# A change to a kernel

A Trainium2 kernel in raw Bass. Each change is traced through the code before it is run; then its result is given, and at the end why.

## The inputs

From the reference program:

~~~python
D_MODEL = 1024
BATCH = 1
SEQ = 128
DEPTH = 2
DEC_BATCH = 1
DEC_SEQ = 1024
PAST_LEN = 128
GRID_W = 64
CHUNK = 64
EPS = 1e-6
HEAD_DIM = 64
D_MIX = D_MODEL
HG_W = D_MIX // 4
SSD_W = D_MIX // 2
RET_W = D_MIX - HG_W - SSD_W
HG_HEADS = HG_W // HEAD_DIM
HG_DK = HEAD_DIM
HG_DV = HEAD_DIM
SSD_HEADS = SSD_W // HEAD_DIM
SSD_P = HEAD_DIM
SSD_N = 64
SSD_GROUPS = 2
SSD_CONV = 3
SSD_CONV_CH = SSD_W + 2 * SSD_GROUPS * SSD_N
RET_HEADS = RET_W // HEAD_DIM
RET_DK = HEAD_DIM
RET_DV = HEAD_DIM
RET_BWD_OFFSET = 0.5
ROPE_BASE = 10000.0
HG_COLS = 5 * HG_W
SSD_COLS = SSD_W + SSD_CONV_CH + 2 * SSD_HEADS
RET_COLS = 4 * RET_W
D_IN = HG_COLS + SSD_COLS + RET_COLS
N_EXPERTS = 16
EC_CAPACITY_FACTOR = 2
D_EXPERT = 512
kernel_name = "hybrid_diffusion_ctx_prefix_step"
_drawn_inputs = setup_inputs
def setup_inputs(seed: int = 0) -> dict:
    key = jax.random.key(seed)
    ks = iter(jax.random.split(key, 32))
    f32 = jnp.float32
    def nrm(shape, scale):
        return jax.random.normal(next(ks), shape, f32) * scale
    L, D = DEPTH, D_MODEL
    dt0 = jnp.exp(jax.random.uniform(next(ks), (L, 2, SSD_HEADS), f32, math.log(1e-3), math.log(1e-1)))
    a0 = jax.random.uniform(next(ks), (L, 2, SSD_HEADS), f32, 1.0, 16.0)
    return {
        "x_prompt": nrm((BATCH, SEQ, D), 1.0),
        "x_sample": nrm((DEC_BATCH, DEC_SEQ, D), 1.0),
        "state_hgrn": nrm((DEC_BATCH, L, 2, HG_HEADS, HG_DK, HG_DV), 0.5),
        "state_ssd": nrm((DEC_BATCH, L, 2, SSD_HEADS, SSD_N, SSD_P), 0.5),
        "state_ret": nrm((DEC_BATCH, L, 2, RET_HEADS, RET_DK, RET_DV), 0.5),
        "c": nrm((DEC_BATCH, D), 1.0),
        "c_ctx": nrm((D,), 1.0),
        "norm1_g": 1.0 + nrm((L, D), 0.02),
        "norm2_g": 1.0 + nrm((L, D), 0.02),
        "final_g": 1.0 + nrm((D,), 0.02),
        "w_ada": nrm((L, D, 6 * D), D ** -0.5),
        "b_ada": nrm((L, 6 * D), 0.02),
        "w_in": nrm((L, D, D_IN), D ** -0.5),
        "w_out": nrm((L, D_MIX, D), D_MIX ** -0.5),
        "hg_lb": nrm((L, 2, HG_W), 1.0),
        "hg_norm_g": 1.0 + nrm((L, HG_W), 0.02),
        "ssd_conv_w": nrm((L, SSD_CONV, SSD_CONV_CH), SSD_CONV ** -0.5),
        "ssd_conv_b": nrm((L, SSD_CONV_CH), 0.02),
        "ssd_dt_bias": dt0 + jnp.log(-jnp.expm1(-dt0)),
        "ssd_a_log": jnp.log(a0),
        "ssd_d": 1.0 + nrm((L, SSD_HEADS), 0.1),
        "ssd_norm_g": 1.0 + nrm((L, SSD_W), 0.02),
        "ret_norm_g": 1.0 + nrm((L, RET_W), 0.02),
        "w_router": nrm((L, D, N_EXPERTS), D ** -0.5),
        "w_gate": nrm((L, N_EXPERTS, D, D_EXPERT), D ** -0.5),
        "w_up": nrm((L, N_EXPERTS, D, D_EXPERT), D ** -0.5),
        "w_down": nrm((L, N_EXPERTS, D_EXPERT, D), D_EXPERT ** -0.5),
    }
def setup_inputs(seed=0):
    import zlib
    import numpy as np
    out = dict(_drawn_inputs(seed))
    spreads = {}
    factors = {'state_hgrn': 8.0,
     'state_ret': 2.705,
     'final_g': 7.878,
     'hg_norm_g': 13.807,
     'ssd_norm_g': 8.226,
     'ret_norm_g': 14.285,
     'norm2_g': 2.903}
    for name, (base, spread) in spreads.items():
        noise = np.random.default_rng([zlib.crc32(name.encode()), seed]).standard_normal(out[name].shape)
        drawn = base * np.exp(spread * noise) if base else spread * noise
        out[name] = jnp.asarray(drawn.astype(out[name].dtype))
    for name, factor in factors.items():
        out[name] = (out[name] * factor).astype(out[name].dtype)
    return out
~~~

## The kernel

This version passes the check below. Parts that the changes do not touch are left out, as marked.

~~~python
import math
from contextlib import ExitStack
import numpy as np
import concourse.bass as bass
from concourse import mybir
F32 = mybir.dt.float32
U8 = mybir.dt.uint8
U32 = mybir.dt.uint32
ALU = mybir.AluOpType
ACT = mybir.ActivationFunctionType
AX = mybir.AxisListType.X
P = 128
# ... lines 13 to 29 left out
NL = 7
# ... lines 31 to 47 left out
def shape_constants():
# ... lines 49 to 55 left out
    masks = np.zeros((P, NL, P), np.float32)
    for lev in range(NL):
        half = P >> (lev + 1)
        mid = t // (2 * half) * 2 * half + half
        masks[:, lev] = (r // (2 * half) == t // (2 * half)) & ((r < mid) != (t < mid))
    for d in range(2):
        for h in range(4):
            lg = math.log1p(-(2.0 ** (-5.0 - 0.5 * d - h)))
            c[:, C_RM + h * P:C_RM + (h + 1) * P] += np.exp(lg * np.abs(t - r)) * ((r <= t) if d == 0 else (r >= t))
            rows = slice(64 * (h % 2), 64 * (h % 2) + 64)
            o = C_RQ + (d * 2 + h // 2) * P
            c[rows, o:o + P] = np.exp(lg * (t + 1 if d == 0 else P - t))
            c[:, C_RK + d * 4 + h] = np.exp(lg * (127 - i if d == 0 else i))
            c[rows, C_RT + d * 2 + h // 2] = np.exp(lg * P)
# ... lines 70 to 80 left out
    return c.astype(np.float32), masks.reshape(P, NL * P)
# ... lines 82 to 84 left out
    def by(self, n, i=None):
        return n * self.k + ((i - self.k if i is not None else 0) + self.start)
    def before(self, n):
        return n * self.k + (1 - self.k)
def trunk(nc, x_prompt, x_sample, state_hgrn, state_ssd, state_ret, c, c_ctx, norm1_g, norm2_g, final_g,
# ... lines 90 to 93 left out
    with ctx:
# ... lines 95 to 104 left out
        lev_mask = sb("lev_mask", [P, NL, P], U8)
# ... lines 106 to 129 left out
        work = sb("work", [P, WORK])
        def carve(start=0):
            at = [start]
            def take(*shape):
                n = int(np.prod(shape))
                assert at[0] + n <= WORK, (at[0], n, WORK)
                v = work[:, at[0]:at[0] + n]
                at[0] += n
                if len(shape) > 1:
                    names = "abcd"[:len(shape)]
                    v = v.rearrange(f"p ({' '.join(names)}) -> p {' '.join(names)}", **dict(zip(names, shape)))
                return v
            return take
        bank = ctx.enter_context(nc.psum_tensor("bank", [P, 8, 512], F32))
        signals, sem = {}, {}
        def by(name, n, i=None):
            return signals[name].by(n, i)
        def before(name, n):
            return signals[name].before(n)
        W_BLOCKS = {"A": [(W_Q, 512)], "B": [(W_F, 512)], "G": [(W_G, 256), (W_DT, 16)], "U": [(W_X, 768)],
                    "V": [(W_RV, 256), (W_RG, 256)], "Z": [(W_Z, 512)], "K": [(W_RQ, 512)]}
        p_w, W_SEM = {}, {}
        take = carve()
        for tag in "ABG":
            p_w[tag] = take(DC, sum(w for _, w in W_BLOCKS[tag]))
        take_late = carve()
        for tag in "ZK":
            p_w[tag] = take_late(DC, 512)
        spare = take_late(DC * (512 + 512 + 272) - 2 * DC * 512)
        for tag in "UV":
            p_w[tag] = take(DC, sum(w for _, w in W_BLOCKS[tag]))
        W_END = DC * (512 + 512 + 272 + 768 + 512)
        slots_f = take(8, NT + 1, HD)
        slots_b = take(8, NT + 1, HD)
        st_f = slots_f.rearrange("p b s v -> p s b v")
        st_b = slots_b.rearrange("p b s v -> p s b v")
        S_END = W_END + 2 * 8 * (NT + 1) * HD
        gate_row = work[:, WORK - 4 * D:WORK].rearrange("p (a b c) -> p a b c", a=2, b=2)
        take = carve(DC * (512 + 512 + 272 + 768))
        a_slab = [take(DC, D) for _ in range(2)]
        a_rows = take(P)
        a_lb = take(DEPTH, 512)
        a_mask = take(NL * P)
        a_lbt = take(4, 512)
        a_lbs = take(DEPTH, 2, 512)
        a_row = take(2 * D)[0:2, :]
        take = carve(W_END)
        p_x = take(D)
        p_xn = take(D)
        h_q = take(2 * P)
# ... lines 180 to 185 stand in the diff
        h_ah = take(4, P)
        h_qe = take(2, 2 * P)
        h_sq = take(256)
        h_sg = take(256)
        take = carve(S_END)
        h_in = [take(4 * 128 * 3) for _ in range(2)]
        H_Q, H_V, H_F, H_K = 0, 256, 512, 1024
        h_tot = [take(3, 2 * P >> i) for i in range(NL + 1)]
        p_h = [take(DC, P) for _ in range(2)]
        p_slab = take(DC, M_STEP)
        p_row = [take(M_STEP) for _ in range(2)]
        h_gate = take(256)
        h_lb = carve(WORK - 1024)(2, 512)
        z_h2 = spare[:, 0:2 * D].rearrange("p (i c t) -> p i c t", i=2, c=DC)
        take = carve(S_END)
        z_h = [z_h2[:, 0], z_h2[:, 1], take(DC, P)]
        l_u = [take(UC, P + 2) for _ in range(2)]
        l_c = take(UC, P)
        l_in = take(512)
        l_r1 = take(512)
        l_r2 = take(512)
        l_rot = take(512)
        l_rqk = take(4, P)
        l_rkb = take(512)
        l_ar = take(4, P)
        l_bc = take(2, 2, P)
        l_pr = take(2, 8, P)
        l_at = take(2, 8, P)
        l_tm = take(5, P)
        l_v1 = take(2, 512)
        l_v2 = take(2, 512)
        l_sk = take(512)
        l_o = take(768)
        l_gate = take(768)
        l_rv = take(256)
        l_qe = take(5, P)
        l_s = l_at.rearrange("p d h t -> p (d h t)")[:, 0:4 * NT * 16].rearrange("p (i t h) -> p i t h", i=4, t=NT)
        take = carve()
        r_w = take(DC, D)
        take = carve(S_END)
        gain_row = take(D)
        r_st = take(2, 8, HD)
        r_o = take(D)
        r_qe = take(9, P)
        r_g = take(D)
        r_gg = take(D)
        r_x = take(D)
        r_t = take(2, 512)
# ... lines 234 to 237 left out
        take = carve(DC * D)
# ... lines 239 to 245 left out
        take = carve()
# ... lines 247 to 253 left out
        e_sg = take(FC, CAP_S + CAP_P)
        e_h = take(FC, CAP_S + CAP_P)
        e_y = take(D)
        e_yp = take(D)
        e_yt = take(DC, CAP_S + CAP_P)
        k_t = take(4, P)
        k_idx = take(2, NE)
        k_val = take(2, NE)
        e_i = take(2)
        e_g = take(2)
        k_m8 = take(8)
        k_i8 = take(8)
        k_j = take(2)
        k_red = take(NT)
        take = carve()
        f_g = take(D)
        f_x = take(2, D)
        f_y = take(2, D)
        f_junk = take(D)
        tick = ctx.enter_context(nc.semaphore("tick"))
        phase_end = ctx.enter_context(nc.semaphore("phase_end"))
        NPH = 6
        def barrier(eng, l, ph):
            eng.drain().then_inc(phase_end, 1)
            eng.wait_ge(phase_end, (l * NPH + ph) * 5)
            eng.sem_inc(tick, 1)
        class Link:
            def __init__(self, eng, name, n):
                self.eng, self.name, self.n, self.i = eng, name, n, 0
            def __call__(self, ins, last=False):
                self.i += 1
                ins.then_inc(sem[self.name], 1)
                if last:
                    assert self.i == signals[self.name].k, (self.name, self.i)
                else:
                    self.eng.wait_ge(sem[self.name], by(self.name, self.n, self.i))
                return ins
            def hold(self, ins):
                self(ins)
                self.eng.sem_inc(tick, 1)
        COUNTS = {
            "a_rows_in": 144, "gain_in": 48, "a_slab0_in": 16, "a_slab1_in": 16, "a_used": 2, "m_in": 32, "m_used": 2, "m_row": 2, "a_vecT": 1, "a_vecs": 2,
# ... lines 296 to 302 stand in the diff
            "l_cv": 4, "l_silu": 1, "l_rope": 4, "l_rkb": 1, "l_v": 2, "l_prf": 1, "l_T": 2, "l_ev3": 1,
            "l_ev4": 2, "l_BC": 2, "l_ar": 2, "l_pe": 1, "l_at": 2, "l_oS": 1, "l_oeR": 1, "l_oeS": 1,
            "l_dS": 4, "l_incA": 1, "l_incD": 2, "l_qe": 1, "l_qc": 1, "l_st": 48,
            "s_in": 128, "s_init": 1, "s_fs": 14, "s_bs": 14, "s_out": 128, "r_w_in": 16, "s_zero": 1,
            "r_in": 48, "r_x_in": 16, "r_st": 1, "r_gg": 1, "r_i1": 1, "r_i2": 1, "r_o": 8, "r_sq": 1,
            "r_red": 2, "r_var": 1, "r_rs": 1, "r_y": 2, "r_yT": 2, "r_yt": 2, "r_out": 2, "r_gy": 2, "r_x1": 1,
            "r_ss": 1, "r_rv2": 1, "r_rs2": 1, "r_xn": 1, "r_xT": 2, "r_ht": 1, "r_lg": 1, "r_lgc": 1,
            "r_xst": 16, "r_nst": 16,
            "k_mx": 3, "k_e": 1, "k_soft": 3, "k_aT": 1, "k_at": 1, "k_r": 3, "k_done": 1, "k_T": 1,
            "e_w0": 32, "e_w1": 32, "e_d0": 16, "e_d1": 16, "e_ic": 1, "e_jc": 1, "e_gc": 1, "e_xg": 32, "e_xT": 3, "e_xtd": 2,
            "e_xta": 1, "e_gu": 4, "e_sg": 4, "e_h": 4, "e_dn": 3, "e_yt": 3, "e_bk": 3, "e_y": 3, "e_sc": 16, "e_scp": 16,
        }
        for group in ("A", "BG", "U", "V", "ZK"):
            for tag in group:
                W_SEM[tag] = f"w_{group}"
            COUNTS[f"w_{group}"] = 16 * sum(len(W_BLOCKS[tag]) for tag in group)
        SWDGE = ("e_xg", "e_sc", "e_scp")
        for name, k in COUNTS.items():
            signals[name] = Signal(k, int(name not in SWDGE))
            sem[name] = ctx.enter_context(nc.semaphore(name))
        const_in, lb_in, cond_in, x_init = (
            ctx.enter_context(nc.semaphore(x)) for x in ("const_in", "lb_in", "cond_in", "x_init"))
        dve_once, act_once, pool_once, primed = (
            ctx.enter_context(nc.semaphore(x)) for x in ("dve_once", "act_once", "pool_once", "primed"))
        def row_bc(v, n):
            return v.rearrange("(a n) -> a n", a=1).broadcast_to([P, n])
        def rows(h):
            return slice(64 * (h % 2), 64 * (h % 2) + 64)
        def halves(v, level, second):
            half = P >> (level + 1)
# ... lines 333 to 340 stand in the diff
            return bass.AP(v.tensor, v.offset + 1, [list(v.ap[0]), [2, m // 2], [m - 1, 2], [0, half]])
        def tile_rows(t):
            return bass.ds(t * P, P)
        LB_DONE = 12
        block = ctx.enter_context(nc.Block())
        @block.sync
        def _(sp):
            sp.dma_start(cst[:, :], const_f).then_inc(const_in, 16)
            sp.dma_start(a_mask, const_m).then_inc(const_in, 16)
            sp.dma_start(cond[:, :, 0], c_ctx.rearrange("(p c) -> p c", c=DC), allow_slow_non_contiguous=True).then_inc(cond_in, 16)
            sp.dma_start(cond[:, :, 1], c[0].rearrange("(p c) -> p c", c=DC), allow_slow_non_contiguous=True).then_inc(cond_in, 16)
            for l in range(DEPTH):
                sp.dma_start(a_lb[:, l, :], row_bc(hg_lb[l].rearrange("d w -> (d w)"), 512)).then_inc(lb_in, 16)
            sp.wait_ge(primed, 1)
            sp.wait_ge(dve_once, LB_DONE)
            sp.sem_inc(tick, 1)
            for l in range(DEPTH):
                sp.dma_start(lb_d[l], a_lbs[:, l].rearrange("p a b -> p (a b)")).then_inc(lb_in, 16)
            sp.wait_ge(lb_in, 16 * 2 * DEPTH)
            sp.sem_inc(tick, 1)
            def load_x(t, n):
                sp.wait_ge(sem["p_xn"], before("p_xn", n))
                sp.sem_inc(tick, 1)
                sp.dma_start(p_x, x_d[tile_rows(t), :]).then_inc(sem["p_x_in"], 16)
            def load_w_in(l, tags):
                for tag in tags:
                    o = 0
                    for c0, w in W_BLOCKS[tag]:
                        sp.dma_start(p_w[tag][:, :, o:o + w], w_in[l].rearrange("(c p) n -> p c n", p=P)[:, :, c0:c0 + w]).then_inc(sem[W_SEM[tag]], 16)
                        o += w
            def store_hT(t, n):
                sp.wait_ge(sem["p_hTd"], by("p_hTd", n))
                sp.sem_inc(tick, 1)
                sp.wait_ge(sem["p_hTa"], by("p_hTa", n))
                sp.sem_inc(tick, 1)
                sp.dma_start(hT_d[t], p_h[t % 2].rearrange("p c t -> p (c t)")).then_inc(sem["p_hst"], 16)
            def store_gate(t, n):
                sp.wait_ge(sem["p_eG"], by("p_eG", n))
                sp.sem_inc(tick, 1)
                sp.dma_start(gates_d[t * P:(t + 1) * P, G_G:G_R], h_gate).then_inc(sem["p_gst"], 16)
            def store_gated(t, n):
# ... lines 382 to 386 left out
                sp.wait_ge(sem["h_oe"], by("h_oe", n))
# ... lines 388 to 575 left out
        def _(pe):
# ... lines 577 to 596 left out
            def block_of(tag, bk, h, c0=0, c1=DC):
                w = p_w[tag]
                for ch in range(c0, c1):
                    mm = pe.matmul(bank[:, bk, 0:w.shape[-1]], h[:, ch, :], w[:, ch, :], start=(ch == 0), stop=(ch == DC - 1))
# ... lines 601 to 652 left out
            def inter(n):
# ... lines 654 to 656 left out
                for b in range(4):
                    for h in range(2):
                        for d in range(2):
                            mm = pe.matmul(bank[:, 7 * h, b * HD:(b + 1) * HD], r_qe[rows(h), d * 4 + b, :], r_st[rows(h), d, (HB[d] if b < 2 else RB[d] - 2) + b, :],
                                           start=(d == 0), stop=(d == 1))
                mm.then_inc(sem["r_i1"], 1)
                for d in range(2):
                    for g in range(2):
                        mm = pe.matmul(bank[:, 1 + g, d * 256:(d + 1) * 256], r_qe[rows(g), 8, :], r_st[rows(g), d, SB[d]:SB[d] + 4, :], start=True, stop=True)
                mm.then_inc(sem["r_i2"], 1)
            def turn_y(n):
                pe.wait_ge(sem["r_y"], by("r_y", n))
                pe.wait_ge(sem["r_yt"], before("r_yt", n))
                for half in range(2):
                    for i in range(4):
                        ch = half * 4 + i
                        mm = turn(bank[:, 3 + half, i * P:(i + 1) * P], r_y[:, ch * P:(ch + 1) * P])
                    mm.then_inc(sem["r_yT"], 1)
            def project(n, half):
                pe.wait_ge(sem["r_yt"], by("r_yt", n))
                pe.wait_ge(sem["r_gy"], before("r_gy", n))
                for ch in range(DC):
                    mm = pe.matmul(bank[:, 5 + half, :], r_yt[:, ch, :], r_w[:, ch, half * 512:(half + 1) * 512], start=(ch == 0), stop=(ch == DC - 1))
                mm.then_inc(sem["r_out"], 1)
            def turn_xn(n):
                pe.wait_ge(sem["r_xn"], by("r_xn", n))
                for half in range(2):
                    for i in range(4):
                        ch = half * 4 + i
                        mm = turn(bank[:, 7 * half, i * P:(i + 1) * P], r_xn[:, ch * P:(ch + 1) * P])
# ... lines 687 to 695 left out
            for l in range(DEPTH):
# ... lines 697 to 708 left out
                for b in range(A_EARLY // P):
                    mm = turn(bank[:, 1, 2 * b:2 * b + 2], a_row[:, b * P:(b + 1) * P], 2)
                mm.then_inc(sem["a_used"], 1)
                barrier(pe, l, 1)
                n = l * NT + 1
                turn_x(n)
                pe.wait_ge(sem["p_hTd"], by("p_hTd", n))
                pe.wait_ge(sem["p_hTa"], by("p_hTa", n))
                for bk, tag in ((0, "A"), (1, "B")):
                    pe.wait_ge(sem[W_SEM[tag]], by(W_SEM[tag], nl))
                    block_of(tag, bk, p_h[0]).then_inc(sem["p_mm"], 1)
                pe.wait_ge(sem["p_q"], by("p_q", n))
                pe.wait_ge(sem["p_eA"], by("p_eA", n))
                block_of("G", 0, p_h[0]).then_inc(sem["p_mm"], 1)
                for t in range(NT):
                    n, m, more = l * NT + t + 1, l * (NT - 1) + t + 1, t + 1 < NT
                    h, x = p_h[(t + 1) % 2], h_in[t % 2]
                    if more:
                        pe.wait_ge(sem["p_eG"], by("p_eG", n))
                        pe.wait_ge(sem["p_eB"], by("p_eB", n))
                        turn_x(n + 1)
                    pe.wait_ge(sem["p_q"], by("p_q", n))
                    pe.wait_ge(sem["h_lc"], before("h_lc", n))
                    for i in range(2):
                        mm = turn(bank[:, 6, i * P:(i + 1) * P], x[:, H_Q + i * P:][:, :P])
                    mm.then_inc(sem["h_T"], 1)
                    pe.wait_ge(sem["p_f"], by("p_f", n))
                    if t:
                        pe.wait_ge(sem["h_oe"], by("h_oe", n - 1, 1))
                    for i in range(4):
                        mm = turn(bank[:, 3, i * P:(i + 1) * P], x[:, H_K + i * P:][:, :P])
                    mm.then_inc(sem["h_T"], 1)
                    pe.wait_ge(sem["h_oe"], before("h_oe", n))
                    for i in range(4):
                        mm = turn(bank[:, 2, i * P:(i + 1) * P], x[:, H_F + (i + 2) % 4 * P:][:, :P])
                    mm.then_inc(sem["h_T"], 1)
                    if more:
                        pe.wait_ge(sem["p_hTd"], by("p_hTd", n + 1))
                        pe.wait_ge(sem["p_hTa"], by("p_hTa", n + 1))
                        block_of("A", 0, h).then_inc(sem["p_mm"], 1)
                        pe.wait_ge(sem["h_ev1"], by("h_ev1", n))
# ... lines 750 to 767 stand in the diff
                    grams(1)
                    for i in range(2, 6):
                        if more:
                            mm = block_of("B", 1, h, 2 * i - 4, 2 * i - 2)
                            if i == 5:
                                mm.then_inc(sem["p_mm"], 1)
                        grams(i)
                    if more:
                        pe.wait_ge(sem["p_q"], by("p_q", n + 1))
                        pe.wait_ge(sem["p_eA"], by("p_eA", n + 1))
                        block_of("G", 0, h, 0, 4)
                    grams(6)
                    if more:
                        block_of("G", 0, h, 4, 8)
                    grams(7)
                    if more:
                        pe.wait_ge(sem["m_row"], by("m_row", m, 1))
                        condition_rows(1, m)
                    pe.wait_ge(sem["h_x"], by("h_x", n))
                    pe.wait_ge(sem["h_ev1"], by("h_ev1", n))
                    for i in range(4):
                        mm = turn(bank[:, 3, i * P:(i + 1) * P], h_K[:, i // 2, (i % 2) * P:(i % 2 + 1) * P])
                    mm.then_inc(sem["h_kb"], 1)
                    if more:
                        condition_columns(m).then_inc(sem["p_mm"], 1)
                    pe.wait_ge(sem["h_lc"], by("h_lc", n))
                    pe.wait_ge(sem["h_kb"], by("h_kb", n))
                    for i in range(4):
                        mm = pe.matmul(bank[:, 3, i * HD:(i + 1) * HD], h_ah[:, i, :], x[:, H_V + i * HD:][:, :HD], start=True, stop=True)
                    mm.then_inc(sem["h_dS"], 1)
                    for i in range(4):
                        mm = pe.matmul(bank[:, 2, i * P:(i + 1) * P], h_kb[:, i * P:(i + 1) * P], x[:, H_V + (i % 2) * P:][:, :P], start=True, stop=True)
                    mm.then_inc(sem["h_dS"], 1)
                barrier(pe, l, 2)
                def take_channels(t, n):
                    pe.wait_ge(sem["z_in"], by("z_in", n))
                    channels_of(z_h[t % 3]).then_inc(sem["u_mm"], 1)
                n = l * NT + 1
                pe.wait_ge(sem["w_U"], by("w_U", nl))
                take_channels(0, n)
                pe.wait_ge(sem["u_ev"], by("u_ev", n))
# ... lines 809 to 824 left out
                for t in range(NT):
                    n, more = l * NT + t + 1, t + 1 < NT
# ... lines 827 to 844 left out
                    for g in range(2):
                        mm = pe.matmul(bank[:, 5 - g, 0:P], l_c[rows(g), 4, :], l_c[rows(g), 5, :], start=True, stop=True)
                    for i in range(4):
                        mm = pe.matmul(bank[:, 5 - i % 2, (2 + i // 2) * P:(3 + i // 2) * P], l_rqk[rows(i), 2 + i // 2, :], l_rqk[rows(i), i // 2, :],
# ... lines 849 to 856 left out
                    if more:
# ... lines 858 to 868 left out
                    if more:
# ... lines 870 to 876 left out
                    if more:
# ... lines 878 to 882 left out
                for i in range(4):
# ... lines 884 to 888 left out
                    for half in range(2):
                        mm = pe.matmul(bank[:, 3 + 2 * (i % 2) + half, :], ones, s_diag[i % 2][:, 4 * half:4 * half + 4, :], start=True, stop=True)
# ... lines 891 to 937 left out
        def _(act):
            def ev(out, in_, func=ACT.Copy, **kw):
                return act.activation(out, in_, func, **kw)
# ... lines 941 to 951 left out
            def square_x(n):
                act.wait_ge(sem["p_x_in"], by("p_x_in", n))
                act.wait_ge(sem["p_rv"], before("p_rv", n))
                act.wait_ge(sem["p_xT"], before("p_xT", n))
                ev(p_xn, p_x, ACT.Square, accum_out=small[:, 0:1]).then_inc(sem["p_ss"], 1)
            def take_row(m, i):
                act.wait_ge(sem["m_used"], by("m_used", m, 1 + i))
                ev(p_row[i], bank[:, 2, 256 * i:256 * (i + 1)]).then_inc(sem["m_row"], 1)
            def modulate_h(t, n):
                act.wait_ge(sem["p_xT"], by("p_xT", n))
                if t >= 2:
                    act.wait_ge(sem["p_hst"], by("p_hst", n - 2))
                for ch in range(4, DC):
                    last = ev(p_h[t % 2][:, ch, :], bank[:, 1, (ch - 4) * P:(ch - 3) * P], ACT.Identity,
                              scale=scale1[:, t, ch:ch + 1], bias=shift1[:, t, ch:ch + 1])
                last.then_inc(sem["p_hTa"], 1)
            def take_query(t, n):
                act.wait_ge(sem["p_mm"], by("p_mm", n, 1))
                act.wait_ge(sem["p_q"], before("p_q", n))
                ev(h_sq, bank[:, 0, 0:256], ACT.Sigmoid)
                ev(h_in[t % 2][:, H_V:H_V + 256], bank[:, 0, 256:512]).then_inc(sem["p_eA"], 1)
            def take_forget(t, n):
                act.wait_ge(sem["p_mm"], by("p_mm", n, 2))
                ev(h_in[t % 2][:, H_F:H_F + 512], bank[:, 1, :], ACT.Sigmoid)
                ev(h_in[t % 2][:, H_K:H_K + 512], bank[:, 1, :], ACT.Sigmoid, scale=-1.0).then_inc(sem["p_eB"], 1)
            def take_gate(n):
                act.wait_ge(sem["p_mm"], by("p_mm", n, 3))
                act.wait_ge(sem["p_eG"], before("p_eG", n))
                ev(h_sg, bank[:, 0, 0:256], ACT.Sigmoid).then_inc(sem["p_sg"], 1)
            def tile_h(t, n, m):
                more = t + 1 < NT
                if more:
                    modulate_h(t + 1, n + 1)
                act.wait_ge(sem["h_T"], by("h_T", n, 1))
                act.wait_ge(sem["h_qk"], before("h_qk", n))
                ev(h_q, bank[:, 6, 0:256], scale=HD ** -0.5).then_inc(sem["h_ev1"], 1)
                act.wait_ge(sem["h_T"], by("h_T", n, 2))
                act.wait_ge(sem["h_x"], before("h_x", n))
                ev(h_K.rearrange("p a b -> p (a b)"), bank[:, 3, :]).then_inc(sem["h_ev1"], 1)
                act.wait_ge(sem["h_T"], by("h_T", n, 3))
                act.wait_ge(sem["h_tt"], before("h_tt", n))
# ... lines 993 to 1004 stand in the diff
                if more:
                    take_row(m, 1)
                act.wait_ge(sem["h_kb"], by("h_kb", n, 1))
                ev(h_kb, bank[:, 3, :]).then_inc(sem["h_kb"], 1)
                if more:
                    take_gate(n + 1)
                act.wait_ge(sem["h_dS"], by("h_dS", n, 1))
                ev(h_o, bank[:, 3, 0:256]).then_inc(sem["h_oe"], 1)
                act.wait_ge(sem["h_dS"], by("h_dS", n))
                act.sem_inc(tick, 1)
                for g in range(2):
                    src = bank[rows(g), 2, :].rearrange("p (d q v) -> p d q v", d=2, q=2)[:, :, :, 64 * g:64 * g + 64]
                    ev(st_f[rows(g), t + 1, HB[0]:HB[0] + 2, :], src[:, 0])
                    last = ev(st_b[rows(g), t, HB[1]:HB[1] + 2, :], src[:, 1])
                last.then_inc(sem["h_oe"], 1)
            def take_channels(t, n):
                act.wait_ge(sem["u_mm"], by("u_mm", n))
                if t >= 2:
                    act.wait_ge(sem["l_cv"], by("l_cv", n - 2))
                u = l_u[t % 2][:, :, 1:P + 1]
                ev(u[:, 0:4, :], bank[:, 0, :].rearrange("p (a b) -> p a b", a=4))
                ev(u[:, 4:6, :], bank[:, 1, 0:256].rearrange("p (a b) -> p a b", a=2)).then_inc(sem["u_ev"], 1)
            def silu_conv(n):
                act.wait_ge(sem["l_cv"], by("l_cv", n))
                ev(l_c, l_c, ACT.Silu).then_inc(sem["l_silu"], 1)
            def take_z(n):
                act.wait_ge(sem["z_mm"], by("z_mm", n, 1))
                act.wait_ge(sem["z_st"], before("z_st", n))
                ev(l_gate[:, 0:512], bank[:, 0, :], ACT.Silu).then_inc(sem["z_eZ"], 1)
            def take_v(n):
                act.wait_ge(sem["z_mm"], by("z_mm", n, 3))
                ev(l_rv, bank[:, 0, 0:256])
                ev(l_gate[:, 512:768], bank[:, 0, 256:512], ACT.Silu).then_inc(sem["z_eV"], 1)
            def tile_l(t, n):
                more = t + 1 < NT
                act.wait_ge(sem["l_T"], by("l_T", n, 2))
                act.wait_ge(sem["l_v"], before("l_v", n))
                ev(l_tm[:, 0:4, :], bank[:, 3, :].rearrange("p (a b) -> p a b", a=4)).then_inc(sem["l_ev3"], 1)
                if t + 2 < NT:
                    take_channels(t + 2, n + 2)
                act.wait_ge(sem["l_BC"], by("l_BC", n))
                act.wait_ge(sem["l_oS"], before("l_oS", n))
                ev(l_at[:, 0].rearrange("p a b -> p (a b)"), bank[:, 6:8, :].rearrange("p a b -> p (a b)"), ACT.Exp).then_inc(sem["l_pe"], 1)
                if more:
# ... lines 1049 to 1055 left out
                for g in range(2):
                    src = bank[rows(g), 2, :].rearrange("p (d q v) -> p d q v", d=2, q=2)[:, :, :, 64 * g:64 * g + 64]
                    ev(st_f[rows(g), t + 1, RB[0]:RB[0] + 2, :], src[:, 0])
                    last = ev(st_b[rows(g), t, RB[1]:RB[1] + 2, :], src[:, 1])
                last.then_inc(sem["l_incA"], 1)
                if more:
# ... lines 1062 to 1074 left out
            def take_down(n):
                for i, bk in enumerate(DOWN_BANK):
# ... lines 1077 to 1079 left out
                    ev(e_yt[:, 3 * i:3 * i + m, :], bank[:, bk, 0:m * (CAP_S + CAP_P)].rearrange("p (a b) -> p a b", a=m)).then_inc(sem["e_yt"], 1)
# ... lines 1081 to 1084 left out
            def take_yT(n):
                for half in range(2):
                    act.wait_ge(sem["r_yT"], by("r_yT", n, half + 1))
                    act.wait_ge(sem["r_out"], before("r_out", n))
                    ev(r_yt[:, 4 * half:4 * half + 4, :], bank[:, 3 + half, :].rearrange("p (a b) -> p a b", a=4)).then_inc(sem["r_yt"], 1)
# ... lines 1090 to 1093 left out
            for l in range(DEPTH):
# ... lines 1095 to 1105 left out
                take_forget(0, n)
# ... lines 1107 to 1164 left out
        def _(dve):
            def tt(out, a, b, op=ALU.mult):
                return dve.tensor_tensor(out, a, b, op)
            def bc(v, n):
                return v.unsqueeze(len(v.shape)).broadcast_to(list(v.shape) + [n])
# ... lines 1170 to 1202 left out
                                             shift1[:, t, ch:ch + 1], ALU.mult, ALU.add)
                last.then_inc(sem["p_hTd"], 1)
            def query(t, n):
                dve.wait_ge(sem["p_eA"], by("p_eA", n))
                tt(h_in[t % 2][:, H_Q:H_Q + 256], bank[:, 0, 0:256], h_sq).then_inc(sem["p_q"], 1)
            def forget(t, n):
                dve.wait_ge(sem["p_eB"], by("p_eB", n))
                f, k = h_in[t % 2][:, H_F:H_F + 512], h_in[t % 2][:, H_K:H_K + 512]
                tt(f, f, h_lb[:, 1, :]).then_inc(sem["p_f"], 1)
                tt(k, k, h_lb[:, 1, :]).then_inc(sem["p_f"], 1)
                dve.wait_ge(sem["p_f"], by("p_f", n, 1))
                dve.scalar_tensor_tensor(out=f, in0=f, scalar=2.0 ** -60, in1=h_lb[:, 0, :], op0=ALU.max, op1=ALU.add).then_inc(sem["p_f"], 1)
            def gate(t, n, m):
                dve.wait_ge(sem["p_sg"], by("p_sg", n))
                dve.wait_ge(sem["p_gst"], before("p_gst", n))
                tt(h_gate, bank[:, 0, 0:256], h_sg)
                if m is not None:
                    tt(mod[:, 4 * t + 12:4 * t + 16, :], bank[:, 0, 272:280].rearrange("p (a b) -> p a b", b=2), bc(vecs[:, 4 * t + 28:4 * t + 32], 2), ALU.add)
                dve.tensor_copy(dt_all[:, t, :], bank[:, 0, 256:272]).then_inc(sem["p_eG"], 1)
            def tile_h(t, n, m):
                more = t + 1 < NT
                x = h_in[t % 2]
                if more:
                    modulate_h(t + 1, n + 1)
                dve.wait_ge(sem["h_ev1"], by("h_ev1", n))
                tt(h_Q, h_q.unsqueeze(1).broadcast_to([P, 2, 2 * P]), h_tot[0][:, 0:2, :]).then_inc(sem["h_qk"], 1)
                tt(h_kk, h_K[:, 0, :], h_K[:, 1, :], ALU.add).then_inc(sem["h_qk"], 1)
                ln = Link(dve, "h_tt", n)
                for i in range(NL):
                    v = h_tot[i].rearrange("p a (b two) -> p a b two", two=2)
                    ln(tt(h_tot[i + 1], v[:, :, :, 0], v[:, :, :, 1]))
                dve.tensor_copy(dec[:, t, 0, HB[0]:HB[0] + 2], h_tot[NL][:, 1, :])
                ln(dve.tensor_copy(dec[:, t, 1, HB[1]:HB[1] + 2], h_tot[NL][:, 0, :]), last=True)
                if t + 2 < NT:
                    norm_x(n + 2)
                if more:
                    query(t + 1, n + 1)
                dst = h_ah.rearrange("p (q h) t -> p h q t", h=2)
                for i in range(8):
                    if i == 7 and more:
                        forget(t + 1, n + 1)
# ... lines 1244 to 1253 stand in the diff
                            src = bank[:, b0 + h, 0:256].rearrange("p (q t) -> p q t", q=2)
                            last = tt(dst[:, h], src, ident.unsqueeze(1).broadcast_to([P, 2, P]))
                        last.then_inc(sem["h_lc"], 1)
                    else:
                        dve.wait_ge(sem["h_lc"], by("h_lc", n, i))
                        dve.sem_inc(tick, 1)
                        src = bank[:, b0:b0 + 2, 0:256].rearrange("p h (q t) -> p h q t", q=2)
                        mask = lev_mask[:, NL - i, :].unsqueeze(1).unsqueeze(1).broadcast_to([P, 2, 2, P])
                        dve.copy_predicated(dst, mask, src).then_inc(sem["h_lc"], 1)
                if more:
                    gate(t + 1, n + 1, m)
            def conv(t, n):
                if t + 1 < NT:
                    dve.wait_ge(sem["u_ev"], by("u_ev", n + 1))
                if t:
                    dve.wait_ge(sem["l_BC"], by("l_BC", n - 1, 1))
                    dve.wait_ge(sem["l_qc"], by("l_qc", n - 1))
                u, v = l_u[t % 2], l_u[(t + 1) % 2]
                ln = Link(dve, "l_cv", n)
                if t == 0:
                    dve.memset(u[:, :, 0:1], 0.0)
                    dve.memset(v[:, :, 0:1], 0.0)
                    last = dve.memset(u[:, :, P + 1:P + 2], 0.0)
                elif t == NT - 1:
                    last = dve.memset(u[:, :, P + 1:P + 2], 0.0)
                else:
                    dve.tensor_copy(u[:, :, P + 1:P + 2], v[:, :, 1:2])
                    last = dve.tensor_copy(v[:, :, 0:1], u[:, :, P:P + 1])
                ln(last)
                for b in range(UC):
                    last = dve.tensor_scalar(l_c[:, b, :], u[:, b, 1:P + 1], vecs[:, 70 + b:71 + b], vecs[:, 82 + b:83 + b], ALU.mult, ALU.add)
                ln(last)
                for j, w0 in ((0, 64), (2, 76)):
                    for b in range(UC):
                        last = dve.scalar_tensor_tensor(out=l_c[:, b, :], in0=u[:, b, j:j + P], scalar=vecs[:, w0 + b:w0 + b + 1], in1=l_c[:, b, :],
                                                        op0=ALU.mult, op1=ALU.add)
                    ln(last, last=(j == 2))
            def take_rqk(n):
                dve.wait_ge(sem["z_mm"], by("z_mm", n, 2))
                dve.wait_ge(sem["l_rope"], before("l_rope", n))
                dve.tensor_copy(l_in, bank[:, 1, :]).then_inc(sem["z_eK"], 1)
            def tile_l(t, n):
                more = t + 1 < NT
# ... lines 1297 to 1312 left out
                if more:
# ... lines 1314 to 1319 left out
                if more:
# ... lines 1321 to 1325 left out
                for d in range(2):
                    dve.wait_ge(sem["l_dS"], by("l_dS", n, 3 + d))
                    dve.sem_inc(tick, 1)
                    for g in range(2):
                        last = dve.tensor_copy((st_f[:, t + 1] if d == 0 else st_b[:, t])[rows(g), SB[d]:SB[d] + 4, :],
                                               bank[rows(g), 6 + d, 256 * g:256 * g + 256].rearrange("p (a b) -> p a b", a=4))
# ... lines 1332 to 1348 left out
            def weighted(e, n):
                dve.wait_ge(sem["e_y"], before("e_y", n))
                dve.sem_inc(tick, 1)
                dve.tensor_copy(e_g[:, 0:1], k_val[:, 0, bass.ds(e, 1)])
                dve.tensor_copy(e_g[0:CAP_P, 1:2], k_val[0:CAP_P, 1, bass.ds(e, 1)]).then_inc(sem["e_gc"], 1)
                dve.wait_ge(sem["e_gc"], by("e_gc", n))
                dve.wait_ge(sem["e_jc"], by("e_jc", n))
                for half in range(2):
                    cols = slice(half * 512, (half + 1) * 512)
                    dve.wait_ge(sem["e_bk"], by("e_bk", n, 1 + half))
                    dve.scalar_tensor_tensor(out=e_y[:, cols], in0=bank[:, half, :], scalar=e_g[:, 0:1],
# ... lines 1360 to 1408 left out
            def gated(kind, n):
                dve.wait_ge(sem["r_x1"], before("r_x1", n))
                for half in range(2):
                    dve.wait_ge(sem["r_out"], by("r_out", n, half + 1))
                    tt(r_gy[:, half * 512:(half + 1) * 512], bank[:, 5 + half, :],
                       gate_row[:, 0, kind, half * 512:(half + 1) * 512]).then_inc(sem["r_gy"], 1)
# ... lines 1415 to 1430 left out
            for l in range(DEPTH):
# ... lines 1432 to 1474 left out
                for d in range(2):
                    for g in range(2):
                        dve.tensor_copy(dec[rows(g), :, d, SB[d]:SB[d] + 4], etot[rows(g), :, 8 * d + 4 * g:8 * d + 4 * g + 4])
# ... lines 1478 to 1532 left out
                def round_(src, kind, r, n):
# ... lines 1534 to 1536 left out
                    dve.tensor_copy(k_t[0:NE, kind, bass.ds(r * 8, 8)], k_i8[0:NE, :].bitcast(U32))
                    dve.tensor_copy(k_t[0:NE, kind + 1, bass.ds(r * 8, 8)], k_m8[0:NE, :])
# ... lines 1539 to 1569 left out
        def _(pool):
            def tt(out, a, b, op=ALU.mult):
                return pool.tensor_tensor(out, a, b, op)
            def bc(v, n):
                return v.unsqueeze(len(v.shape)).broadcast_to(list(v.shape) + [n])
# ... lines 1575 to 1622 left out
            for l in range(DEPTH):
# ... lines 1624 to 1628 left out
                def rope(t, n):
# ... lines 1630 to 1636 left out
                    v1, v2, vo = (v.rearrange("p (m two i) -> p m two i", two=2, i=32) for v in (l_r1, l_r2, l_rot))
# ... lines 1638 to 1721 left out
                def gather(e, n):
# ... lines 1723 to 1725 left out
                    pool.tensor_copy(e_i[:, 0:1].bitcast(U32), k_idx[:, 0, bass.ds(e, 1)].bitcast(U32))
                    pool.tensor_copy(e_i[0:CAP_P, 1:2].bitcast(U32), k_idx[0:CAP_P, 1, bass.ds(e, 1)].bitcast(U32)).then_inc(sem["e_ic"], 1)
# ... lines 1728 to 1730 left out
                    pool.indirect_dma_start(e_x, None, xn_d, bass.IndirectOffsetOnAxis(ap=e_i[:, 0:1].bitcast(U32), axis=0)).then_inc(sem["e_xg"], 16)
                    pool.indirect_dma_start(e_xp[0:CAP_P, :], None, xn_d, bass.IndirectOffsetOnAxis(ap=e_i[0:CAP_P, 1:2].bitcast(U32), axis=0))\
                        .then_inc(sem["e_xg"], 16)
                def scatter(e, n):
# ... lines 1735 to 1738 left out
                    pool.tensor_copy(k_j[:, 0:1].bitcast(U32), k_idx[:, 0, bass.ds(e, 1)].bitcast(U32))
                    pool.tensor_copy(k_j[0:CAP_P, 1:2].bitcast(U32), k_idx[0:CAP_P, 1, bass.ds(e, 1)].bitcast(U32)).then_inc(sem["e_jc"], 1)
# ... lines 1741 to 1743 left out
                    pool.indirect_dma_start(x_d, bass.IndirectOffsetOnAxis(ap=k_j[:, 0:1].bitcast(U32), axis=0), e_y, None, compute_op=ALU.add)\
                        .then_inc(sem["e_sc"], 16)
                    pool.indirect_dma_start(x_d, bass.IndirectOffsetOnAxis(ap=k_j[0:CAP_P, 1:2].bitcast(U32), axis=0), e_yp[0:CAP_P, :], None, compute_op=ALU.add)\
# ... lines 1747 to 1784 left out
~~~

## The check

Each version is built for the chip and then run in the instruction-level simulator with its race detector on. The run must end, and the outputs must be finite and agree with the reference within bounds. A version can fail by a data race, a semaphore race, a deadlock, NaN or inf, wrong values, a read of memory that it has not written, or a refusal by the build. The simulator fills memory that was never written with NaN and refuses most reads of bytes that still belong to an earlier tile.

## Change 1, to the kernel above

~~~diff
--- before.py
+++ after.py
@@ -180,6 +180,7 @@
         h_kk = take(2 * P)
         h_Q = take(2, 2 * P)
         h_K = take(2, 2 * P)
+        h_kc = take(2 * P)
         h_o = take(256)
         take = carve(W_END + 10 * (NT + 1) * HD)
         h_kb = take(512)
@@ -296,7 +297,7 @@
             "a_diag": 4, "a_rowmm": 4, "a_rowcp": 5,
             "p_x_in": 16, "p_ss": 1, "p_rv": 1, "p_rstd": 1, "p_xn": 1, "p_xT": 1, "p_hTd": 1, "p_hTa": 1, "p_hst": 16,
             "p_mm": 3, "p_eA": 1, "p_q": 1, "p_eB": 1, "p_f": 3, "p_sg": 1, "p_eG": 1, "p_gst": 16,
-            "h_T": 3, "h_ev1": 3 , "h_qk": 2, "h_tt": 8, "h_x": 7, "h_kb": 2,
+            "h_T": 3, "h_ev1": 3 , "h_qk": 2, "h_tt": 8, "h_x": 14, "h_kc": 7, "h_kb": 2,
             "h_lv": 8, "h_lc": 8, "h_dS": 2, "h_oe": 2, "h_qe": 1, "h_st": 48, "h_lb": 16,
             "z_in": 16, "u_mm": 1, "u_ev": 1, "z_mm": 3, "z_eZ": 1, "z_eK": 1, "z_eV": 1, "z_st": 32,
             "l_dt": 18, "l_bmm": 1, "l_bex": 1, "l_dec0": 1,
@@ -333,8 +334,9 @@
             lead = " ".join("xyz"[:len(v.shape) - 2])
             w = v.rearrange(f"p {lead} (n two i) -> p {lead} n two i", two=2, i=half)
             return w[(slice(None),) * (len(v.shape) - 1) + (slice(None), int(second), slice(None))]
-        def crossed(pair, half):
-            return bass.AP(pair.tensor, pair.offset, [list(pair.ap[0]), [2 * half, P // half], [2 * P + half, 2], [1, half]])
+        def crossed(pair, half, part=slice(0, P), c=slice(0, 2 * P)):
+            v = pair[part]
+            return bass.AP(v.tensor, v.offset + c.start, [list(v.ap[0]), [2 * half, (c.stop - c.start) // (2 * half)], [2 * P + half, 2], [1, half]])
         def opposite(tot, first, half):
             m = 2 * P // half
             v = tot[:, first:, :]
@@ -750,18 +752,15 @@
                         condition_rows(0, m)
                     def grams(i):
                         bk, half = 4 if i % 2 == 0 else 6, 1 << (i - 1) if i else 0
+                        if i:
+                            pe.wait_ge(sem["h_kc"], by("h_kc", n, i))
                         if i >= 2:
-                            pe.wait_ge(sem["h_x"], by("h_x", n, i - 1))
+                            pe.wait_ge(sem["h_x"], by("h_x", n, 2 * i - 2))
                             pe.wait_ge(sem["h_lc"], by("h_lc", n, i - 1))
-                        for d in range(2 if i else 1):
-                            for j in range(4):
-                                c = slice(j // 2 * P, (j // 2 + 1) * P)
-                                o = bank[:, bk + j % 2, c]
-                                if i == 0:
-                                    mm = pe.matmul(o, h_kk[rows(j), c], h_q[rows(j), c], start=True, stop=True)
-                                    continue
-                                o, q = (v.rearrange("p (n two i) -> p n two i", two=2, i=half)[:, :, 1 - d, :] for v in (o, h_Q[rows(j), 1 - d, c]))
-                                mm = pe.matmul(o, h_K[rows(j), d, c], q, start=True, stop=True)
+                        for j in range(4):
+                            c = slice(j // 2 * P, (j // 2 + 1) * P)
+                            k, q = (h_kk[rows(j), c], h_q[rows(j), c]) if i == 0 else (h_kc[rows(j), c], crossed(h_Q, half, rows(j), c))
+                            mm = pe.matmul(bank[:, bk + j % 2, c], k, q, start=True, stop=True)
                         mm.then_inc(sem["h_lv"], 1)
                     pe.wait_ge(sem["h_qk"], by("h_qk", n))
                     grams(0)
@@ -993,12 +992,24 @@
                 t1 = h_tot[0].rearrange("p a b -> p (a b)")
                 ev(t1[:, 0:512], bank[:, 2, :])
                 ev(t1[:, 512:768], bank[:, 2, 0:256]).then_inc(sem["h_ev1"], 1)
+                def pack_keys(i):
+                    half = 1 << (i - 1)
+                    if i >= 2:
+                        act.wait_ge(sem["h_x"], by("h_x", n, 2 * i - 3))
+                        act.wait_ge(sem["h_lv"], by("h_lv", n, i))
+                    v = h_kc.rearrange("p (n two i) -> p n two i", two=2, i=half)
+                    ev(v, crossed(h_K, half)).then_inc(sem["h_kc"], 1)
+                act.wait_ge(sem["h_ev1"], by("h_ev1", n))
+                pack_keys(1)
                 if t + 2 < NT:
                     square_x(n + 2)
                 if more:
                     take_query(t + 1, n + 1)
                     take_row(m, 0)
-                    take_forget(t + 1, n + 1)
+                for i in range(2, NL + 1):
+                    pack_keys(i)
+                    if i == 6 and more:
+                        take_forget(t + 1, n + 1)
                 act.wait_ge(sem["h_x"], by("h_x", n))
                 act.wait_ge(sem["h_st"], before("h_st", n))
                 ev(h_qe.rearrange("p a b -> p (a b)"), h_Q.rearrange("p a b -> p (a b)")).then_inc(sem["h_qe"], 1)
@@ -1244,10 +1255,11 @@
                     dve.wait_ge(sem["h_lv"], by("h_lv", n, i + 1))
                     if i:
                         half = 1 << (i - 1)
-                        for pair, first in ((h_Q, 0), (h_K, 1)):
+                        if i == 1:
+                            dve.wait_ge(sem["h_kc"], by("h_kc", n, 1))
+                        for pair, first in ((h_K, 1), (h_Q, 0)):
                             v = crossed(pair, half)
-                            last = tt(v, v, opposite(h_tot[i - 1], first, half))
-                        last.then_inc(sem["h_x"], 1)
+                            tt(v, v, opposite(h_tot[i - 1], first, half)).then_inc(sem["h_x"], 1)
                     b0 = 4 if i % 2 == 0 else 6
                     if i == 0:
                         for h in range(2):
~~~

### Trace

1. Hunks in order.
 - `h_kc = take(2 * P)` goes between `h_K` and `h_o` in the `carve(W_END)` list.
 - `h_x` goes from 7 to 14, and `h_kc` is a new semaphore of 7.
 - `crossed` gains a partition slice and a column slice.
 - `grams` issues 4 matmuls per level, reading `h_kc` and a crossed `h_Q`, into banks 4/5 or 6/7.
 - ACT gains `pack_keys(1..7)`, and `take_forget` moves between packs 6 and 7.
 - DVE updates `h_K` before `h_Q`, with one `h_x` increment each, and waits for `h_kc` at level 1.

2. Indexing of `crossed`. With the defaults the counts are `[2*half, 128/half]`, `[256+half, 2]`, `[1, half]`, as before. It takes direction 0 at first halves and direction 1 at second halves. The old code used `h_Q[.., 1 - d, c]` at sub-block `1 - d`, which is direction 1 in second halves and direction 0 in first halves, so the queries match. For a query in the second half, the mask keeps keys of the first half, formerly from `h_K[.., 0]`; the pack puts exactly those there. Same-half products are masked off by `copy_predicated`.

3. Shapes. For half 1 a matmul reads counts 64, 2, 1; for half 8, 8, 2, 8; for half 64, 1, 2, 64. Each is 128 columns against `bank[:, bk + j % 2, c]`. A flat output with a multi-dimension moving operand also stands in `pe.matmul(bank[:, 3 + 2 * (i % 2) + half, :], ones, s_diag[...])`. Dim 0 alone carries partitions, and all later steps stay inside the row. Both operands start at partition 0 or 64. The pack is fp32 SBUF to SBUF on ACT with three free dims, on both sides `[P, 128/half, 2, half]`. Legal.

4. Does each pack see the right keys? Pack 1 waits for `by("h_ev1", n)`, after ACT's own `h_K` write. Pack i waits for `h_x` at 2i-3: pack 2 at 1, pack 4 at 5, pack 7 at 11. DVE's K increment of level i-1 is number 2(i-1)-1 = 2i-3, so they agree. PE waits for 2i-2, the Q increment of level i-1: level 2 at 2, level 7 at 12. Final waits ask for 14, and seven levels times two give 14.

5. Can `h_kc` be overwritten while PE reads it? Pack i waits for `h_lv` at i, which is grams 0..i-1 done. Pack 1 of the next tile follows ACT's wait for `by("h_x", n)`, and DVE reached that after `h_lv` 8. Closed.

6. Can DVE change `h_K` under a pack? For level i it waits for `h_lv` i+1, the end of grams(i), which itself waited for `h_kc` i. Level 1 has a direct wait too. Closed.

7. Is there a cycle? Grams(6) needs pack 6, which needs K of level 5 and grams(5). ACT then does `take_forget`, needing `p_mm` 2; PE signals that in the B part at i == 5, before grams(5). Pack 7 needs K of level 6, which DVE gives after grams(6). DVE calls `forget` only at i == 7, after `take_forget` was reached. PE's G block waits for `p_q` and `p_eA`. `p_eA` comes from `take_query` before pack 2; `take_row(m, 0)` needs `condition_rows(0, m)`, which stands before grams. No cycle in printed lines.

8. Where does `h_kc` land? Offsets from `W_END`: `p_x` 0, `p_xn` 1024, `h_q` 2048, `h_kk` 2304, `h_Q` 2560, `h_K` 3072, `h_kc` 3584, `h_o` 3840 to 4096. Formerly `h_o` was 3584 to 3840. The next list starts at 10 * (NT+1) * 64; with 1024 + 128 rows NT is 9, so at 6400. There is room before that list, but is the gap free?

9. `slots_f = take(8, NT + 1, HD)` also starts at `W_END`: eight blocks of 640 columns, followed by `slots_b` at 5120. During this phase `tile_h` writes `st_f[rows(g), t + 1, HB[0]:HB[0] + 2, :]` and `st_b[.., t, HB[1]:..]`. The definition of `HB` is left out, but the passing layout bounds it. Blocks 0 to 5 cover 0 to 3840, fully occupied by the old list through `h_o`, whose buffers are rewritten every tile. A forward state kept for the later phases can only live in blocks 6 and 7, 3840 to 5120. Correspondingly blocks 0 and 1 of `slots_b` are 5120 to 6400, ending exactly where `h_kb` starts. The free gap was filled exactly by the hgrn states.

10. So the new `h_o`, 3840 to 4096, lies on block 6, slots 0 to 3 (slot s at 3840 + 64s).
 - Tile 0: `ev(h_o, bank[:, 3, 0:256])`, then `st_f` slot 1 is written at 3904 to 3968, over columns 64 to 127 of `h_o`. The printed store path waits for `by("h_oe", n)`, both increments, so it sees damaged `h_o`.
 - Tile 1: `h_o` overwrites slot 1, then slot 2 is written inside it.
 - Tile 4: slot 5 is outside, but `h_o` again covers slots 1 to 3.
 - Tile 8: after the last trip, slots 1, 2 and 3 of block 6 hold tile 8's `h_o` instead of state increments. Both layers do this.

11. Is the overlap also a race? The store waits for both `h_oe` increments, and the next `h_o` write follows ACT's wait for `before("h_st", n)`, so the DMA side is ordered. Between `ev(h_o)` and the `st_f` write, ACT waits only for `h_dS`, which does not show `h_o` complete; two ACT writes overlap in tiles 0 to 2. The Trainium skill calls ACT's queue strict FIFO; whether the detector objects to such a write pair is not settled by printed lines. All values are finite and the bytes were written.

12. Weighing. Packing algebra, counts and waits hold. The certain fault on every schedule is `h_o` shifted onto hgrn forward states, spoiling three tiles' state increments and three tiles' outputs with finite, unrelated numbers. The scaled states and norm gains give no reason for this to stay within bounds. A race report on the ACT pair is the lesser possibility. The forecast is wrong values.

Verdict before the run: it gives wrong values (chance of passing: 4 in 100).

### Result

The version failed with a data race.

~~~text
RaceCondition: Single-core race (core 0)
WRITE(work) without proper synchronization with prior op WRITE(work) which is Activation instruction #45, but this WRITE is only synchronized with Activation instructions through #43.
Prior Instruction I-8507 : ACT Activation wait:S[h_dS]>=2 out=[dt.float32@work_set+24448:[[48024, 128], [1, 256]]] in=[dt.float32@bank_set+1536:[[4096, 128], [1, 256]], 0, 1, 0] func=ActivationFunctionType.Copy  update:S[h_oe]++1
Current Instruction I-8510 : ACT Activation out=[dt.float32@work_set+24512:[[48024, 64], [640, 2], [1, 64]]] in=[dt.float32@bank_set+1024:[[4096, 64], [128, 2], [1, 64]], 0, 1, 0] func=ActivationFunctionType.Copy 
~~~

## Trying a fix

Step 10 found the overlap and step 11 left the race open: I-8507 is `ev(h_o, ...)` at 24448 (`W_END` 20608 + 3840), I-8510 the `st_f` slot-1 write at 24512. Moving `h_kc` behind `h_sg` returns `h_o` to 24192.

~~~diff
--- before.py
+++ after.py
@@ -181,5 +181,4 @@
         h_Q = take(2, 2 * P)
         h_K = take(2, 2 * P)
-        h_kc = take(2 * P)
         h_o = take(256)
         take = carve(W_END + 10 * (NT + 1) * HD)
@@ -189,4 +188,5 @@
         h_sq = take(256)
         h_sg = take(256)
+        h_kc = take(2 * P)
         take = carve(S_END)
         h_in = [take(4 * 128 * 3) for _ in range(2)]
~~~

`h_o` ends again at 24448, where block 6 begins. `h_kc` takes 29056 to 29312, below `S_END` 30848: block 5 of `slots_b`, slots 2 to 5, whose earlier slots `h_sg` already covers in this phase. Tile 0's packs ran before the report. The remaining risk is a left-out access to those columns, or a fault in a later tile; the packing waits and indexing traced cleanly, so passing is likely. Chance of passing: 88 in 100.

The patched version passed the check.

The run confirms that the move is enough for the check, the comparison of outputs included; the patched version was not run on a chip. The patch cures the fault: `h_o` no longer shares columns with the state slots that `tile_h` writes. It adds no wait and gives up no part of the change; `h_kc` only takes 256 other columns, after `h_sg`. That no left-out line uses the new columns of `h_kc` in this phase rests on the passing run.

## Why change 1 failed

The rule, by the message: an overlapping ACT write needs the earlier write's completion, even on the same engine. ACT's wait for `h_dS` shows what PE finished, and nothing there waits for the `h_oe` increment on `ev(h_o, ...)`. Before the change, disjoint addresses protected these lines. A chip would be harmed whatever the order: one set of bytes cannot hold both `h_o` and a state increment (inferred: not run, and the lines that read the slots later are left out).

The trace in hindsight. Steps 8 to 10 found the overlap, and their addresses recount correctly. Step 11 even named the blamed pair, then left it open: "whether the detector objects to such a write pair is not settled by printed lines". It leaned on ACT's strict FIFO queue, which gives issue order and not completion. The Trainium skill's VectorE page reports a stale same-engine read for a ScalarE accumulator output too. The printed code also waits on its own engine: `act.wait_ge(sem["h_ev1"], by("h_ev1", n))` stands before `pack_keys(1)`, and `Link` waits after each DVE step of a chain except the last. That discipline pointed to a race at `ev(h_o, ...)`.

Step 12 then ranked the race as "the lesser possibility". It is met in tile 0, while wrong values would show only when outputs are compared at the end. They are the same overlap's second effect, which the failing run stopped too early to show; the patched version has neither.

To carry over. When a new take shifts later buffers in a shared carve, compare each shifted range with every other view of the same columns. If two writes then overlap, even on one engine, and no wait or explicit drain shows, directly or through another engine, that the first has completed, expect a race report before any comparison of values.
